# A change to a kernel

A Trainium2 kernel in raw Bass. Each change is traced through the code before it is run; then its result is given, and at the end why.

## The inputs

From the reference program:

~~~python
D_MODEL = 1024
BATCH = 1
SEQ = 512
DEPTH = 1
HEAD_DIM = 64
Q_BLOCK = 128
NSA_Q_HEADS = 8
NSA_KV_GROUPS = 2
NSA_HPG = NSA_Q_HEADS // NSA_KV_GROUPS
CMP_BLOCK = 32
CMP_STRIDE = 16
CMP_HIDDEN = 4 * HEAD_DIM
SLC_BLOCK = 64
N_SELECT = 16
N_LOCAL_FORCED = 2
WIN = 512
DIL_PATTERNS = ((128, 1), (512, 4), (2048, 16))
DIL_HPG = 4
DIL_HEADS = DIL_HPG * len(DIL_PATTERNS)
REL_BUCKETS = 32
REL_MAX_DIST = 2048
N_HEADS_TOTAL = NSA_Q_HEADS + DIL_HEADS
D_FF = 2816
EPS = 1e-6
NEG = -1e30
BIG = 1e30
NSA_Q_W = NSA_Q_HEADS * HEAD_DIM
NSA_KV_W = NSA_KV_GROUPS * HEAD_DIM
DIL_W = DIL_HEADS * HEAD_DIM
PROJ_WIDTHS = (NSA_Q_W, NSA_KV_W, NSA_KV_W, NSA_KV_W, NSA_KV_W, NSA_KV_W, NSA_KV_W,
               3 * NSA_Q_HEADS, DIL_W, DIL_W, DIL_W, D_MODEL, D_MODEL)
PROJ_WIDTH = sum(PROJ_WIDTHS)
BRANCH_A_W = NSA_Q_W
BRANCH_B_W = DIL_HPG * HEAD_DIM
kernel_name = "hybrid_nsa_dilated_macaron_block"
_drawn_inputs = setup_inputs
def setup_inputs(seed: int = 0) -> dict:
    key = jax.random.key(seed)
    ks = jax.random.split(key, 24)
    def w(k, shape, fan_in):
        return jax.random.normal(k, shape, jnp.float32) * fan_in ** -0.5
    def gain(k):
        return 1.0 + 0.05 * jax.random.normal(k, (DEPTH, D_MODEL), jnp.float32)
    L = DEPTH
    return {
        "x": jax.random.normal(ks[0], (BATCH, SEQ, D_MODEL), jnp.float32),
        "ffn1_norm_pre": gain(ks[1]),
        "ffn1_w_gu": w(ks[2], (L, D_MODEL, 2 * D_FF), D_MODEL),
        "ffn1_w_down": w(ks[3], (L, D_FF, D_MODEL), D_FF),
        "ffn1_norm_post": gain(ks[4]),
        "mix_norm_pre": gain(ks[5]),
        "w_in": w(ks[6], (L, D_MODEL, PROJ_WIDTH), D_MODEL),
        "cmp_pos_k": 0.1 * jax.random.normal(ks[7], (L, CMP_BLOCK, HEAD_DIM), jnp.float32),
        "cmp_w1_k": w(ks[8], (L, CMP_BLOCK * HEAD_DIM, CMP_HIDDEN), CMP_BLOCK * HEAD_DIM),
        "cmp_w2_k": w(ks[9], (L, CMP_HIDDEN, HEAD_DIM), CMP_HIDDEN),
        "cmp_pos_v": 0.1 * jax.random.normal(ks[10], (L, CMP_BLOCK, HEAD_DIM), jnp.float32),
        "cmp_w1_v": w(ks[11], (L, CMP_BLOCK * HEAD_DIM, CMP_HIDDEN), CMP_BLOCK * HEAD_DIM),
        "cmp_w2_v": w(ks[12], (L, CMP_HIDDEN, HEAD_DIM), CMP_HIDDEN),
        "w_branch_nsa": w(ks[13], (L, BRANCH_A_W, D_MODEL), BRANCH_A_W),
        "w_branch_dil": w(ks[14], (L, BRANCH_B_W, D_MODEL), BRANCH_B_W),
        "w_out": w(ks[15], (L, D_MODEL, D_MODEL), D_MODEL),
        "mix_norm_post": gain(ks[16]),
        "ffn2_norm_pre": gain(ks[17]),
        "ffn2_w_gu": w(ks[18], (L, D_MODEL, 2 * D_FF), D_MODEL),
        "ffn2_w_down": w(ks[19], (L, D_FF, D_MODEL), D_FF),
        "ffn2_norm_post": gain(ks[20]),
        "rel_bias": 0.1 * jax.random.normal(ks[21], (REL_BUCKETS, N_HEADS_TOTAL), jnp.float32),
    }
def setup_inputs(seed=0):
    import zlib
    import numpy as np
    out = dict(_drawn_inputs(seed))
    spreads = {}
    factors = {'cmp_pos_k': 5.941, 'ffn2_norm_post': 3.745}
    for name, (base, spread) in spreads.items():
        noise = np.random.default_rng([zlib.crc32(name.encode()), seed]).standard_normal(out[name].shape)
        drawn = base * np.exp(spread * noise) if base else spread * noise
        out[name] = __import__('jax').numpy.asarray(drawn.astype(out[name].dtype))
    for name, factor in factors.items():
        out[name] = (out[name] * factor).astype(out[name].dtype)
    return out
~~~

## The kernel

This version passes the check below. Parts that the changes do not touch are left out, as marked.

~~~python
import itertools
import math
import concourse.bass as bass
import numpy as np
from concourse import mybir
F32 = mybir.dt.float32
F32R = mybir.dt.float32r
ALU = mybir.AluOpType
ACT = mybir.ActivationFunctionType
AX_X = mybir.AxisListType.X
P = 128
S, D, F = 512, 1024, 2816
NT = S // P
KD = D // P
KF = F // P
HD = 64
NSA_H, NSA_G, HPG = 8, 2, 4
DIL_H, SLOTS = 12, 4
CB, CS = 32, 16
NCMP = (S - CB) // CS + 1
CPAD = 32
# ... lines 22 to 36 left out
CMP_W = 1024
# ... lines 38 to 43 left out
TAB_W = D2_AT + D12_W
assert TAB_W == 5 * S
CMP_ZERO = CB - 1 + CS * (CPAD - 1)
W = 2048
UP, DOWN = KF, KF // 2
FFN1 = 0
PROJ = FFN1 + UP + DOWN
NPROJ, NV, NCOMP = 10, 4, 4
MIX = PROJ + NPROJ
GATE = MIX + NV + NCOMP
NGATE = 8
BDIL = GATE + NGATE
BNSA = BDIL + 1
# ... lines 57 to 65 stand in the diff
def bucket(d):
    d = np.maximum(d, 0)
    exact = BUCKETS // 2
# ... lines 69 to 88 left out
    for first, end, step in ((NSA_AT, CMP_AT, 1), (CMP_AT, D0_AT, 1), (D0_AT, D1_AT, 1), (D1_AT, D2_AT, 1), (D2_AT, TAB_W, 4)):
# ... lines 90 to 110 left out
def place(row):
    kind, h, t, _ = row
    b, half = int(kind == "w"), h // HPG
# ... lines 114 to 116 left out
def layer_kernel(nc, x, g1_pre, w1_gu, w1_down, g1_post, gm_pre, w_in, pos_k, cw1_k, cw2_k,
# ... lines 118 to 123 left out
    K = 1024
    ARENA = 207 * K
    base = (nc.sbuf_base + 31) // 32 * 32
# ... lines 127 to 132 left out
    ring_raw = at("ring_raw", 48 * K, [2, W])
    ring_hi = at("ring_hi", 64 * K, [2, W], F32R)
    ring_lo = at("ring_lo", 80 * K, [2, W], F32R)
    R = 96 * K
# ... lines 137 to 169 left out
    hid_row = at("hid_row", R + 89 * K, [2, 2, P])
    gates_row = at("gates_row", R + 96 * K, [S])
    vc_diag = at("vc_diag", R + 100 * K + 128, [NSA_G, HPG * HD])
# ... lines 173 to 221 left out
    kc_pad = small("kc_pad", [2 * NSA_G, CPAD])
    ps = nc.alloc_psum_tensor("ps", [P, 8, S], F32)
    vec_dram = nc.dram_tensor("bias_by_distance", [20, TAB_W], F32, kind="Internal").ap()
# ... lines 225 to 228 left out
    rep_c = nc.dram_tensor("bias_rows_compressed", [CPAD, NSA_H, CMP_W], F32, kind="Internal").ap()
# ... lines 230 to 232 left out
    sem = lambda name: nc.alloc_semaphore(name)
    raw_loaded = [sem("raw_loaded0"), sem("raw_loaded1")]
    hi_half, g1_loaded = sem("hi_half"), sem("g1_loaded")
    o_ready, w_half = sem("o_ready"), sem("w_half")
    g_scaled, up_scaled = sem("g_scaled"), sem("up_scaled")
    hi_ready, lo_ready, w_used = sem("hi_ready"), sem("lo_ready"), sem("w_used")
# ... lines 239 to 243 left out
    act_read, dve_read = sem("act_read"), sem("dve_read")
# ... lines 245 to 257 left out
    hid_ready, c2_done, kc_ready = sem("hid_ready"), sem("c2_done"), sem("kc_ready")
    stack_ready, gates_exp = sem("stack_ready"), sem("gates_exp")
    hidT_done, hidT_ready, g_row_ready, gT_done = sem("hidT_done"), sem("hidT_ready"), sem("g_row_ready"), sem("gT_done")
    s_done, s_biased, p_ready, pT_done, pT_ready, o_read = (
        sem("s_done"), sem("s_biased"), sem("p_ready"), sem("pT_done"), sem("pT_ready"), sem("o_read"))
# ... lines 263 to 279 left out
    heads2 = lambda ap: ap.rearrange("p (a b) -> p a b", b=HD)
    by_k = lambda ap: ap.rearrange("(k p) c -> p k c", p=P)
    MODES = ((0, 0), (0, 1), (1, 0))
    ring = (ring_hi, ring_lo)
    xn = (xn_hi, xn_lo)
    hT = (hT_hi, hT_lo)
# ... lines 286 to 294 left out
    def stats_of(u):
        return stat_dil if u < NDU else stat_nsa
# ... lines 297 to 303 stand in the diff
    def v_of(i, t):
        return v_nat[:, t, 256 * i:256 * i + 256] if i < 2 else v_all[:, t, 256 * (i - 2):256 * (i - 1)]
    def y_event(p, j):
        if j < 2 * NT - 1:
            return y_done, (2 * NT - 1) * p + j + 1
        return w_used, (PROJ, FFN2, STEPS)[p]
# ... lines 310 to 312 left out
    def b_event(m):
        return (b_done, m + 1) if m < KD - 1 else (w_used, BDIL + 1)
    def a_event(m):
        return (a_done, m + 1 - m // 4) if m % 4 < 3 else (w_used, BNSA + m // 4 + 1)
    ALL = DIL + CMP + NSA
    NU = len(ALL)
    block = nc.Block()
    with block:
        @block.sync
        def _(sp):
            for t in range(NT):
                sp.dma_start(x_tok[:, t, :], x[t * P:t * P + P, :]).then_inc(x_loaded[t], 16)
            def load(i, c, first, second):
                if not (isinstance(i, int) and 2 * i + c < 2):
                    sp.wait_ge(lo_ready, 2 * i + (c - 1))
                for dst, src in (first, second):
                    sp.dma_start(dst, src).then_inc(raw_loaded[c % 2], 16)
# ... lines 330 to 340 left out
            def load_cols(n, w, c0):
                v = view(n, 256)
                src = by_k(w[:, c0:c0 + 256])
# ... lines 344 to 347 left out
            def load_ffn(w_gu, w_down, base):
                for u in range(2):
                    load_up(w_gu, base, 0, u)
                with sp.Fori(1, UP // 2) as i:
                    for u in range(2):
                        load_up(w_gu, base, i, u)
                load_down(w_down, base + UP, 0, 0)
                with sp.Fori(0, (DOWN - 1) // 2) as i:
                    for u in range(1, 3):
                        load_down(w_down, base + UP, i, u)
# ... lines 358 to 361 left out
            load_two(PROJ + 3, w_in, KSLC, KWIN)
            for i in range(3):
# ... lines 364 to 377 stand in the diff
            v = view(BDIL, D)
            load(0, BDIL, (v[:, 0, :], w_bd[0:P, :]), (v[:, 1, :], w_bd[P:2 * P, :]))
            for i in range(2):
                v, src = view(BNSA + i, S), by_k(w_bn[:, i * S:i * S + S])
                load(0, BNSA + i, (v[:, 0:2, :], src[:, 0:2, :]), (v[:, 2:4, :], src[:, 2:4, :]))
            for i in range(4):
                v = view(OUT + i, D)
                load(0, OUT + i, (v[:, 0, :], w_out[2 * i * P:(2 * i + 1) * P, :]),
                     (v[:, 1, :], w_out[(2 * i + 1) * P:(2 * i + 2) * P, :]))
            load_ffn(w2_gu, w2_down, FFN2)
            for j in range(2 * NT):
                t, cols = j // 2, slice(j % 2 * S, j % 2 * S + S)
# ... lines 390 to 393 left out
        def _(pool):
# ... lines 395 to 398 left out
            pool.affine_select(out=ident[:, :], in_=ident[:, :], compare_op=ALU.not_equal, fill=1.0,
                               base=0, pattern=[[-1, P]], channel_multiplier=1).then_inc(consts, 1)
            pool.affine_select(out=valid[:, :], in_=valid[:, :], compare_op=ALU.is_ge, fill=0.0,
                               base=-(CB - 1), pattern=[[0, 1]], channel_multiplier=1).then_inc(consts, 1)
            pool.wait_ge(consts, 5)
            pool.tensor_tensor(stack[:, 0:HD], ident[:, 0:HD], ident[:, HD:P], ALU.add).then_inc(stack_ready, 1)
            pool.tensor_tensor(stack[0:48, HD:HD + 24], ident[0:48, 0:24], ident[0:48, 24:48], ALU.add).then_inc(stack_ready, 1)
            pool.dma_start(tab[0:20, :], rel).then_inc(small_loaded, 16)
            pool.memset(bias_vec[0:20, :], MASKED).then_inc(vec_filled, 1)
            def load_gain(g):
                pool.dma_start(gain_rows[:, :], bass.AP(tensor=g.tensor, offset=0, ap=[[0, P], [1, D]])).then_inc(gain_loaded, 16)
# ... lines 410 to 419 left out
            for dst, head, at0 in ((rep_n, 0, NSA_AT), (rep_d0, NSA_H, D0_AT), (rep_d1, NSA_H + SLOTS, D1_AT),
                                   (rep_d2, NSA_H + 2 * SLOTS, D2_AT), (rep_c, 0, CMP_AT)):
                rows, heads, width = dst.shape
                src = bass.AP(tensor=vec_dram.tensor, offset=head * TAB_W + at0,
                              ap=[[0, rows], [TAB_W, heads], [1, width]])
                pool.dma_start(dst, src).then_inc(rows_stored, 16)
# ... lines 426 to 431 left out
            pool.wait_ge(w_used, PROJ)
            pool.dma_start(wg_raw[:, :, :], by_k(w_in[:, GN:GN + 24])).then_inc(wg_loaded, 16)
            for dst, w2 in ((w2k[:, :, 0, :], cw2_k), (w2k[:, :, 1, :], cw2_k), (w2v[:, :, :], cw2_v)):
                pool.dma_start(dst, w2.rearrange("(c p) d -> p c d", p=P)).then_inc(w2_loaded, 16)
# ... lines 436 to 438 left out
            for g in range(NSA_G):
                for h in range(HPG):
                    src = bass.AP(tensor=rep_c.tensor, offset=(g * HPG + h) * CMP_W + CMP_ZERO - (CB - 1),
                                  ap=[[NSA_H * CMP_W - CS, CPAD], [1, S]])
                    pool.dma_start(bias_cT[h * CPAD:(h + 1) * CPAD, g, :], src).then_inc(cmp_loaded, 16)
            pool.wait_ge(dve_read, 3)
            for i, pair in enumerate((pair_k, pair_v)):
                for g in range(NSA_G):
                    src = kv4[g * HD:g * HD + HD, i, :]
                    pool.dma_start(pair[0:HD, g, :], src).then_inc(pairs_loaded[i], 16)
                    pool.dma_start(pair[HD:P, g, 0:S - 1], src[:, 1:S]).then_inc(pairs_loaded[i], 16)
            pool.wait_ge(act_read, PAIR_PROJ + 2)
            pool.wait_ge(dve_read, NPROJ + 2)
# ... lines 452 to 454 left out
            def add_half(pair, half):
                pool.wait_ge(o_nsa_read, 2 * pair + half + 1)
                for b in range(2):
# ... lines 458 to 468 left out
                    pool.wait_ge(branch_added, 4 * pair + 2 * half + b + 1)
# ... lines 470 to 488 left out
            for g in range(3):
                for r in range(4):
                    c = e_n[:, 0, r, :] if g == 0 else c_p[:, r, g - 1, :]
                    pool.tensor_tensor(o_dil[:, g, r, :, :], o_dil[:, g, r, :, :],
                                       c.unsqueeze(2).broadcast_to([P, SLOTS, HD]), ALU.mult).then_inc(odil_scaled, 1)
            for pair in range(1, HPG):
                for half in range(2):
                    add_half(pair, half)
# ... lines 497 to 501 left out
        def _(act):
            def hi(i, c, paired=False):
# ... lines 504 to 510 stand in the diff
                if paired:
# ... lines 512 to 518 stand in the diff
                act.wait_ge(w_used, n - 1)
                for h in range(2):
                    hi_half_of(n, h, paired)
            def root():
                act.activation(sd[:, :], x_ss[:, :], ACT.Sqrt, scale=1.0 / D, bias=eps[:, :]).then_inc(sd_ready, 1)
            def warm_root():
                act.wait_ge(consts, 5)
                act.activation(warm[:, :], eps[:, :], ACT.Sqrt, scale=1.0 / D, bias=eps[:, :])
            def hi_x(r, m):
                act.wait_ge(xT_done, KD * r + m + 1)
                act.activation(xn_hi[:, m, :], ps[:, X_BANKS[r][m], :], ACT.Copy,
# ... lines 530 to 553 left out
            def ffn(base, pair0, h0, p):
                def up(i, u):
                    act.wait_ge(g_scaled, 2 * i + (h0 + u + 1))
                    act.activation(silu_g[:, u, :], silu_g[:, u, :], ACT.Silu).then_inc(act_read, 1)
# ... lines 558 to 560 left out
                    act.activation(hT_hi[:, bass.ds(i * (2 * S) + u * S, S)], h_f32[:, u, :], ACT.Copy).then_inc(hhi_ready, 1)
# ... lines 562 to 595 left out
            hi(0, PROJ + 1, paired=True)
            for m in range(KD):
                hi_x(1, m)
            square_x(1)
            hi(0, PROJ + 2)
# ... lines 601 to 607 stand in the diff
                    act.activation(wg[:, :, 0:24], wg_raw[:, :, :], ACT.Copy).then_inc(wg_hi_ready, 1)
# ... lines 609 to 633 stand in the diff
                                           ps[:, 6, P:2 * P].rearrange("p (c g n) -> p g c n", g=NSA_G, n=CPAD)[:, g].unsqueeze(2)
                                           .broadcast_to([P, 2, HPG, CPAD]), ACT.Silu)
                    e.then_inc(hidT_ready, 1)
# ... lines 637 to 654 left out
            def take_o(u):
                act.wait_ge(pv_done, u + 1)
                _, j, r0, _ = ALL[u][0]
                rows = len(ALL[u])
                act.activation(o_dil[:, j // SLOTS, r0:r0 + rows, j % SLOTS, :],
# ... lines 660 to 665 stand in the diff
                    act.activation(gates_row[0:48, :], ps[0:48, 7, :], ACT.Copy).then_inc(g_row_ready, 1)
                if u == 8:
# ... lines 668 to 675 left out
            hi(0, GATE + 1)
            for i in range(NGATE):
                n = GATE + i
                act.wait_ge(gates_scaled, i + 1)
                both = sig[:, 2 * i:2 * i + 2, :].rearrange("p a b -> p (a b)")
                act.activation(both, both, ACT.Sigmoid).then_inc(act_read, 1)
                hi(0, n + 2)
                if i == 4:
                    for c in range(2):
                        act.wait_ge(yd_summed, 3 * (c + 1))
                        act.activation(yd_hi[:, c, :], yd[:, c, :], ACT.Copy).then_inc(ydhi_ready, 1)
                if i == 6:
                    for c in range(4):
                        act.wait_ge(ynT_done, c + 1)
                        act.activation(yn_hi[:, c, :], ps[:, 4 + c, :], ACT.Copy).then_inc(ynhi_ready, 1)
            hi(0, BDIL + 2)
            for i in range(2):
                for m in range(4 * i, 4 * i + 4):
                    act.wait_ge(merged, m + 1)
                    act.activation(xn_hi[:, m, :], mrg[:, m % 2, 1, :], ACT.Copy).then_inc(mhi_ready, 1)
# ... lines 696 to 698 left out
            hi_halves(FFN2)
            take_y(1)
            hi(0, FFN2 + 1)
# ... lines 702 to 704 left out
            ffn(FFN2, PAIR_FFN2, UP, 2)
        @block.vector
        def _(dve):
            chained = [0]
            def chain(instruction):
                chained[0] += 1
                instruction.then_inc(dve_chain, 1)
# ... lines 712 to 719 stand in the diff
                    e = dve.tensor_tensor(dst, src, f32(r), ALU.subtract)
                e.then_inc(lo_ready, 1)
            def lo_half_of(n, h, count, paired=False):
                dve.wait_ge(*((hi_ready, n + 1) if h else (hi_half, count)))
                if paired:
# ... lines 725 to 734 stand in the diff
                dve.reciprocal(rstd[:, :], sd[:, :]).then_inc(rstd_ready, 1)
                dve.wait_ge(rb_ready, i + 1)
# ... lines 737 to 740 left out
            def add_y(p):
# ... lines 742 to 747 left out
                def add(t, c):
                    cols = slice(c * S, c * S + S)
# ... lines 750 to 764 left out
            def ffn(base, pair0, h0, p):
                def up(i, u):
                    first = isinstance(i, int) and 2 * i + u < 2
                    slot = (base + u) % 2
                    dve.wait_ge(w_used, 2 * i + (base + u + 1))
# ... lines 770 to 775 left out
                    dve.wait_ge(act_read, 2 * i + (pair0 + u + 1))
# ... lines 777 to 809 left out
            lo_half_of(0, 0, 1).then_inc(w_half, 1)
            lo_x(0, 1)
            lo_x(0, 2)
            lo_half_of(0, 1, 1).then_inc(lo_ready, 1)
# ... lines 814 to 832 left out
            def take(dst, n, scale, strided):
                for c in range(2):
                    to, of, by = dst[:, c, :], ps[:, 2 * (n % 2) + c, :], rb[:, :]
                    if strided:
                        to = to.rearrange("p (r l) -> p l r", r=4)
                        of, by = of.rearrange("p (l r) -> p l r", r=4), by.rearrange("p (l r) -> p l r", r=4)
                    e = dve.scalar_tensor_tensor(out=to, in0=of, scalar=scale, in1=by, op0=ALU.mult, op1=ALU.mult)
                e.then_inc(dve_read, 1)
            def blocks(i, pair):
# ... lines 842 to 847 left out
                for g in range(NSA_G):
                    src = pair[:, g, :].rearrange("p (n l) -> p l n", l=CS)
                    for half in range(2):
                        dst = blk[:, 8 * half:8 * half + 8, g * CPAD:g * CPAD + NCMP]
                        e = dve.tensor_tensor(dst, src[:, 0:CS:2, half:half + NCMP],
                                              posT[:, i, 8 * half:8 * half + 8].unsqueeze(2).broadcast_to([P, 8, NCMP]),
                                              ALU.add)
                    e.then_inc(blk_ready, 1)
# ... lines 856 to 861 stand in the diff
                    take(kv4[:, 2 * (i - 2):2 * (i - 2) + 2, :], n, 1.0, False)
                elif i < 7:
# ... lines 864 to 870 stand in the diff
                    dve.tensor_tensor(wg[:, :, 24:48], wg_raw[:, :, :], f32(wg[:, :, 0:24]), ALU.subtract).then_inc(wg_lo_ready, 1)
                if i in (5, 7):
                    blocks((i - 5) // 2, pair_k if i == 5 else pair_v)
                if i in (6, 8):
# ... lines 875 to 900 stand in the diff
                    return bias_d0[:, h, DIL_KEYS - P * len(keys):DIL_KEYS]
                if kind == "d12":
                    return bias_d12[:, h - SLOTS, :]
                return bias_n[:, h, S - P * len(keys):S]
            def add_bias(u):
# ... lines 906 to 908 left out
                if NDU <= u < N0:
                    t = u - NDU
                    sc = ps[:, u % 4, 0:256]
                    chain(dve.tensor_reduce(nm_c[:, t % 2, :], sc.rearrange("p (h n) -> p h n", n=CPAD), AX_X, ALU.min))
                    dve.tensor_tensor(s_sb[:, u % 2, 0:256].rearrange("p (g h n) -> p h g n", g=NSA_G, n=CPAD),
                                      sc.rearrange("p (h g n) -> p h g n", g=NSA_G, n=CPAD),
                                      nm_c[:, t % 2, :].rearrange("p (h g) -> p h g", g=NSA_G).unsqueeze(3)
                                      .broadcast_to([P, HPG, NSA_G, CPAD]), ALU.subtract).then_inc(s_biased, 1)
# ... lines 917 to 951 left out
            def take_half(pair, half):
# ... lines 953 to 967 left out
                if pair:
                    dve.wait_ge(branch_added, 4 * (pair - 1) + 2 * half + 2)
                dve.tensor_tensor(heads2(o_tmp[:, half, :]), heads2(ps[:, 6 + half, :]),
                                  f.unsqueeze(2).broadcast_to([P, 8, HD]), ALU.mult).then_inc(o_nsa_read, 1)
# ... lines 972 to 1025 left out
            for i in range(NGATE):
                n = GATE + i
                dve.wait_ge(w_used, n + 1)
                if i == 4:
                    dve.wait_ge(branch_added, 4 * HPG)
# ... lines 1031 to 1035 left out
                if i == 3:
                    for c in range(2):
                        for g in range(3):
                            dve.wait_ge(ydT_done, 3 * c + g + 1)
                            src = ps[:, 4 + (3 * c + g) % 4, :]
                            if g == 0:
                                dve.tensor_copy(yd[:, c, :], src).then_inc(yd_summed, 1)
                            else:
                                dve.wait_ge(yd_summed, 3 * c + g)
                                dst = yd[:, c, :].rearrange("p (l r) -> p r l", r=4)
# ... lines 1046 to 1056 left out
            for m in range(KD):
                if m == 4:
                    lo(0, BDIL + 1)
                dve.wait_ge(act_read, PAIR_GATE + 4 + m // 2 + 1)
                dve.wait_ge(*b_event(m))
                dve.tensor_tensor(sig[:, KD + m, :], sig[:, KD + m, :], ps[:, 4 + m % 4, :], ALU.mult).then_inc(b_gated, 1)
            lo(0, BDIL + 2)
            for m in range(KD):
# ... lines 1065 to 1072 left out
                    dve.tensor_tensor(xn_lo[:, done, :], mrg[:, done % 2, 1, :], f32(xn_hi[:, done, :]),
                                      ALU.subtract).then_inc(mlo_ready, 1)
                if m % 4 == 3:
# ... lines 1076 to 1082 stand in the diff
                if m == 3:
                    lo(0, FFN2 + 1)
            ffn(FFN2, PAIR_FFN2, UP, 2)
        @block.tensor
        def _(pe):
            def part(kind, slot, k0, width):
                return ring[kind][:, slot, k0:k0 + width]
            def cols_step(slot, norm=None, between={}, pair=None, half=None):
                for k in range(KD):
                    if k in between:
                        between[k]()
                    if norm is not None:
                        pe.wait_ge(*xlo_event(norm, k))
                    if half is not None and k == KD // 2:
                        pe.wait_ge(*half)
                    for c in range(2):
                        for i, (a, b) in enumerate(MODES):
                            e = pe.matmul(ps[:, 2 * (slot if pair is None else pair) + c, :], part(a, slot, k * 256 + c * P, P), xn[b][:, k, :],
                                          start=(k == 0 and i == 0), stop=(k == KD - 1 and i == 2))
                e.then_inc(w_used, 1)
# ... lines 1103 to 1136 left out
            def ffn(base, h0, p):
                def up(i, u):
                    if p == 0 and isinstance(i, int) and 2 * i + u == 0:
                        pe.wait_ge(w_half, 1)
                    else:
                        pe.wait_ge(lo_ready, 2 * i + (base + u + 1))
                    if not (isinstance(i, int) and 2 * i + u < 2):
                        pe.wait_ge(up_scaled, 2 * i + (h0 + u - 1))
                    norm, between, half = None, {}, None
                    if isinstance(i, int) and i == 0:
                        if u == 0:
                            norm = p
                            between = transpose_rest(p) if p else {2: lambda: transpose_x(0, 6), 3: lambda: transpose_x(0, 7),
                                                                   5: transpose_gains}
# ... lines 1151 to 1157 stand in the diff
                    for t in (2, 3, 0, 1) if n == 0 else range(NT):
                        if n == 0 and t == 0:
                            pe.wait_ge(up_scaled, h0 + UP)
                        for c in range(2):
                            j = 2 * t + c
# ... lines 1163 to 1169 stand in the diff
                                e.then_inc(y_done, 1)
                    e.then_inc(w_used, 1)
                for u in range(2):
# ... lines 1173 to 1195 left out
            def proj(i, u):
                pe.wait_ge(lo_ready, 2 * i + (PROJ + u + 1))
                first = isinstance(i, int) and i == 0
                if not first:
                    pe.wait_ge(dve_read, 2 * i + (u - 1))
                cols_step((PROJ + u) % 2, 1 if first and u == 0 else None,
                          ({6: lambda: spread_rstd(1, 7)} if u else transpose_rest(1)) if first else {})
            for u in range(2):
                proj(0, u)
            with pe.Fori(1, NPROJ // 2) as i:
# ... lines 1206 to 1212 stand in the diff
                    pe.wait_ge(blo_ready, kv + 1)
# ... lines 1214 to 1222 stand in the diff
                pe.wait_ge(hid_ready, kv + 1)
                if kv == 0:
                    pe.wait_ge(stack_ready, 2)
                else:
                    pe.wait_ge(hidT_ready, 1)
                for c in range(2):
                    e = pe.matmul(ps[:, 6, (2 * kv + c) * 64:(2 * kv + c) * 64 + 64], hid_row[:, kv, c, :], stack[:, 0:64],
                                  start=True, stop=True)
                e.then_inc(hidT_done, 1)
            def second_layer():
                pe.wait_ge(w2_loaded, 48)
                pe.wait_ge(hidT_ready, 2)
                for c in range(2):
                    pe.matmul(ps[:, 6, 256:320], w2k[:, c, :, :].rearrange("p a b -> p (a b)"), hid_k[:, c, :],
                              start=(c == 0), stop=(c == 1))
                for g in range(NSA_G):
                    for c in range(2):
                        e = pe.matmul(ps[:, 6, 3 * P + g * HD:3 * P + g * HD + HD],
# ... lines 1241 to 1269 stand in the diff
                    return 0, 0
                return (HD, 0) if (kind, t) == ("w", 2) else (0, HD)
            def operands(row):
                before, after = widen(row)
                kind, h, t, keys = row
                if kind[0] == "d":
                    rows = slice((h % 2) * HD, (h % 2) * HD + HD)
                    q = qd[rows, h // 2, t * P:t * P + P]
                    k = kd[rows, h // 2, keys[0] * P:(keys[-1] + 1) * P]
                    v = [v_all[:, x, 256 + h * HD:256 + h * HD + HD + after] for x in keys]
                else:
                    g = h // HPG
                    rows = slice(g * HD, g * HD + HD)
                    q = qn[rows, h % HPG, t * P:t * P + P]
                    k = kv4[rows, 2 + (kind == "w"), keys[0] * P:(keys[-1] + 1) * P]
                    c0 = (kind == "w") * P + g * HD
                    v = [v_all[:, x, c0 - before:c0 + HD + after] for x in keys]
                return q, k, v
            def scores(u):
                if u >= 4:
                    pe.wait_ge(s_biased, u - 2)
                if NDU <= u < N0:
                    for t in (u - NDU, u - NDU + 1):
                        tokens = slice(t * P, t * P + P)
                        bank = (NDU + t) % 4
                        by_group = ps[:, bank, 0:256].rearrange("p (h g n) -> p g h n", g=NSA_G, n=CPAD)
                        for g in range(NSA_G):
                            pe.matmul(by_group[:, g], bias_cT[:, g, tokens], ident[:, :], start=(g == 0), stop=False,
                                      skip_group_check=True)
                        for h in range(HPG):
                            e = pe.matmul(ps[:, bank, 64 * h:64 * h + P], qn[:, h, tokens],
                                          kc_pad[:, :, :].rearrange("p g n -> p (g n)"), start=False, stop=True, skip_group_check=True)
                        e.then_inc(s_done, 1)
                    return
                c0 = 0
                for i in range(len(ALL[u])):
                    c1 = c0 + P * len(ALL[u][i][3])
                    for half in range(2):
                        q, k, _ = operands(ALL[u + half][i])
                        e = pe.matmul(ps[:, (u + half) % 4, c0:c1], q, k, start=True, stop=True)
                        if i == len(ALL[u]) - 1:
                            e.then_inc(s_done, 1)
                    c0 = c1
# ... lines 1313 to 1325 left out
            def values(u):
# ... lines 1327 to 1339 left out
                for i, row in enumerate(ALL[u]):
                    _, _, v = operands(row)
                    if u < NDU:
                        bank, o0 = 6 + u % 2, i * HD
                    else:
                        bank, o0 = 7 - row[2] % 2, place(row) * HD
                    before, after = widen(row)
                    for j, vj in enumerate(v):
                        e = pe.matmul(ps[:, bank, o0 - before:o0 + HD + after], pT_sb[:, u % 2, x * P:x * P + P], vj,
# ... lines 1349 to 1351 left out
            def attend(i):
                if 2 <= i < NU + 2:
                    transposes(i - 2)
                u = i - 3
# ... lines 1356 to 1361 stand in the diff
                        pe.wait_ge(v_loaded, 16)
                    if u == N0:
                        pe.wait_ge(yc_ready, NT)
                    if u >= N0 + 10 and (u - N0) % 10 in (0, 6):
                        pe.wait_ge(o_nsa_read, (u - N0) // 10 * 2 - 1 + (u - N0) % 10 // 6)
                    values(u)
            def gate_step(i, between={}):
# ... lines 1369 to 1375 stand in the diff
                    e = pe.matmul(ps[0:24, 7, :], wg[:, k, 0:24], xn_lo[:, k, :], start=False, stop=(k == KD - 1),
# ... lines 1377 to 1392 stand in the diff
                    pe.wait_ge(cmp_loaded, 16 * NSA_H)
                    pe.wait_ge(gates_ready, 1)
                if i >= 4 and i % 2 == 0:
                    scores(i)
# ... lines 1397 to 1404 left out
            pe.wait_ge(o_nsa_read, 2 * HPG)
# ... lines 1406 to 1418 left out
            pe.wait_ge(branch_added, 4 * HPG)
# ... lines 1420 to 1426 left out
            pe.wait_ge(lo_ready, BDIL + 1)
            pe.wait_ge(ydlo_ready, 2)
            pe.wait_ge(ynlo_ready, 4)
            ydp, ynp = (yd_hi, yd_lo), (yn_hi, yn_lo)
            for m in range(KD):
                if m >= 4:
# ... lines 1433 to 1439 stand in the diff
            for m in range(KD):
                n = BNSA + m // 4
                if m % 4 == 0:
                    pe.wait_ge(lo_ready, n + 1)
                if m >= 4:
# ... lines 1445 to 1451 stand in the diff
            for i in range(4):
                n = OUT + i
                pe.wait_ge(lo_ready, n + 1)
                pe.wait_ge(mlo_ready, 2 * i + 2)
                for t in (2, 3, 0, 1) if i == 0 else range(NT):
                    if i == 0 and t == 0:
                        pe.wait_ge(a_gated, KD)
                    for c in range(2):
# ... lines 1460 to 1466 stand in the diff
                e.then_inc(w_used, 1)
            renew_x(2, 0)
            ffn(FFN2, UP, 2)
# ... lines 1470 to 1483 left out
        args.append(nc.dram_tensor(name, a.shape, mybir.dt.from_np(a.dtype), kind="ExternalInput").ap())
# ... lines 1485 to 1488 left out
~~~

## The check

Each version is built for the chip and then run in the instruction-level simulator with its race detector on. The run must end, and the outputs must be finite and agree with the reference within bounds. A version can fail by a data race, a semaphore race, a deadlock, NaN or inf, wrong values, a read of memory that it has not written, or a refusal by the build. The simulator fills memory that was never written with NaN and refuses most reads of bytes that still belong to an earlier tile.

## Change 1, to the kernel above

~~~diff
--- before.py
+++ after.py
@@ -57,9 +57,11 @@
 OUT = BNSA + 2
 FFN2 = OUT + 4
 STEPS = FFN2 + UP + DOWN
-V_STEP = (0, 2, 4, 7)
-C_STEP = (1, 3, 5, 6)
-V_BANK = (2, 0, 2, 2)
+MIX_LOADS = (("c", 0), ("v", 0), ("v", 1), ("c", 1), ("v", 2), ("c", 2), ("v", 3), ("c", 3))
+MIX_ENDS = (("c", 0), ("v", 0), ("c", 1), ("v", 1), ("c", 2), ("v", 2), ("c", 3), ("v", 3))
+V_BANK = ((2, 3), (0, 1), (2, 3), (7, 4))
+def ring_slot(n):
+    return (n + (n >= GATE or n in (MIX + 4, MIX + 5))) % 2
 PAIR_PROJ = UP
 PAIR_GATE = PAIR_PROJ + NV
 PAIR_FFN2 = PAIR_GATE + NGATE
@@ -297,7 +299,7 @@
     def paired_views(dst, c):
         out = []
         for h in range(2):
-            to = dst[:, c % 2, :].rearrange("p (k h g d) -> p k h g d", h=2, g=2, d=HD)[:, :, h]
+            to = dst[:, ring_slot(c), :].rearrange("p (k h g d) -> p k h g d", h=2, g=2, d=HD)[:, :, h]
             of = ring_raw[:, c % 2, :].rearrange("p (k g h d) -> p k g h d", h=2, g=2, d=HD)[:, :, :, h]
             out.append((to, of))
         return out
@@ -364,14 +366,12 @@
                 load_cols(PROJ + 4 + i, w_in, QD + 256 * i)
             for i in range(3):
                 load_cols(PROJ + 7 + i, w_in, KDL + 256 * i)
-            for step in range(NV + NCOMP):
-                if step in C_STEP:
-                    i = C_STEP.index(step)
+            for step, (kind, i) in enumerate(MIX_LOADS):
+                if kind == "c":
                     load_cols(MIX + step, (cw1_k, cw1_v)[i // 2][(i % 2) * D:(i % 2) * D + D, :], 0)
-                elif step == V_STEP[2]:
+                elif i == 2:
                     load_two(MIX + step, w_in, VSLC, VWIN)
                 else:
-                    i = V_STEP.index(step)
                     load_cols(MIX + step, w_in, VDL + (256 * (i + 1) if i < 2 else 0))
             for i in range(NGATE):
                 load_cols(GATE + i, w_in, GA + 256 * i)
@@ -504,7 +504,7 @@
                 act.wait_ge(raw_loaded[c % 2], 32 * i + 32 * (c // 2 + 1))
                 if not (isinstance(i, int) and 2 * i + c < 2):
                     act.wait_ge(w_used, 2 * i + (c - 1))
-                for dst, src in paired_views(ring_hi, c) if paired else [(ring_hi[:, c % 2, :], ring_raw[:, c % 2, :])]:
+                for dst, src in paired_views(ring_hi, c) if paired else [(ring_hi[:, ring_slot(c), :], ring_raw[:, c % 2, :])]:
                     e = act.activation(dst, src, ACT.Copy)
                 e.then_inc(hi_ready, 1)
             def hi_half_of(n, h, paired=False):
@@ -512,7 +512,7 @@
                     dst, src = paired_views(ring_hi, n)[h]
                 else:
                     half = slice(h * (W // 2), (h + 1) * (W // 2))
-                    dst, src = ring_hi[:, n % 2, half], ring_raw[:, n % 2, half]
+                    dst, src = ring_hi[:, ring_slot(n), half], ring_raw[:, n % 2, half]
                 act.activation(dst, src, ACT.Copy).then_inc(hi_ready if h else hi_half, 1)
             def hi_halves(n, paired=False):
                 act.wait_ge(raw_loaded[n % 2], 32 * (n // 2 + 1))
@@ -601,7 +601,9 @@
             root()
             for i in range(NPROJ):
                 n = PROJ + i
-                if i:
+                if i == NPROJ - 1:
+                    hi_halves(n + 2)
+                elif i:
                     hi(0, n + 2)
                 if i == 1:
                     act.wait_ge(wg_loaded, 16)
@@ -609,25 +611,22 @@
                 if i in (6, 8):
                     act.wait_ge(blk_ready, 2 if i == 6 else 4)
                     act.activation((kb if i == 6 else vb)[:, :, 0:64], blk[:, :, :], ACT.Copy).then_inc(bhi_ready, 1)
-            for step in range(NV + NCOMP):
-                n = MIX + step
-                act.wait_ge(w_used, n + 1)
-                if n + 2 <= GATE:
-                    hi_halves(n + 2)
-                if step in V_STEP:
-                    i = V_STEP.index(step)
+            for step, (kind, i) in enumerate(MIX_ENDS):
+                act.wait_ge(w_used, MIX + step + 1)
+                if (kind, i) in (("c", 1), ("c", 3)):
+                    act.activation(hid_row[:, i // 2, :, :].rearrange("p c j -> p (c j)"), ps[:, 4 + i // 2, 0:256],
+                                   ACT.Copy).then_inc(hid_ready, 1)
+                if MIX + step + 2 <= GATE:
+                    hi_halves(MIX + step + 2)
+                if kind == "v":
                     for t in range(2):
-                        e = act.activation(v_of(i, t), ps[:, V_BANK[i], t * 256:t * 256 + 256],
+                        e = act.activation(v_of(i, t), ps[:, V_BANK[i][0], t * 256:t * 256 + 256],
                                            ACT.Copy, scale=rstd[:, t:t + 1])
                     e.then_inc(act_read, 1)
-                if step in (C_STEP[1], C_STEP[3]):
-                    kv = C_STEP.index(step) // 2
-                    act.activation(hid_row[:, kv, :, :].rearrange("p c j -> p (c j)"), ps[:, 4 + kv, 0:256],
-                                   ACT.Copy).then_inc(hid_ready, 1)
-                if step == V_STEP[2]:
+                if (kind, i) == ("c", 2):
                     act.wait_ge(hidT_done, 1)
                     act.activation(hid_k[:, :, :].rearrange("p c n -> p (c n)"), ps[:, 6, 0:P], ACT.Silu).then_inc(hidT_ready, 1)
-                if step == C_STEP[3]:
+                if (kind, i) == ("c", 3):
                     act.wait_ge(hidT_done, 2)
                     for g in range(NSA_G):
                         e = act.activation(hid_v[:, :, g, :, :],
@@ -660,6 +659,15 @@
                                heads2(ps[:, 6 + u % 2, 0:HD * rows]), ACT.Copy).then_inc(o_read, 1)
             for u in range(NU):
                 exps(u)
+                if u == 1:
+                    act.wait_ge(c2_done, 1)
+                    for g in range(NSA_G):
+                        rows = slice(g * HD, g * HD + HD)
+                        act.activation(kc_pad[rows, g, :], ps[rows, 6, 256 + g * CPAD:256 + g * CPAD + CPAD], ACT.Copy)
+                    for h in range(HPG):
+                        rows = slice(h * CPAD, (h + 1) * CPAD)
+                        e = act.activation(vc_diag[rows, :, h * HD:h * HD + HD], heads2(ps[rows, 6, 3 * P:4 * P]), ACT.Copy)
+                    e.then_inc(kc_ready, 1)
                 if u == 2:
                     act.wait_ge(gn_done, 1)
                     act.wait_ge(v_stored, 16)
@@ -712,8 +720,8 @@
                 dve.wait_ge(dve_chain, chained[0])
             def lo(i, c, paired=False):
                 dve.wait_ge(hi_ready, 2 * i + (c + 1))
-                whole = [(ring_lo[:, c % 2, :], ring_raw[:, c % 2, :])]
-                rounded = [ring_hi[:, c % 2, :]]
+                whole = [(ring_lo[:, ring_slot(c), :], ring_raw[:, c % 2, :])]
+                rounded = [ring_hi[:, ring_slot(c), :]]
                 if paired:
                     whole, rounded = paired_views(ring_lo, c), [dst for dst, _ in paired_views(ring_hi, c)]
                 for (dst, src), r in zip(whole, rounded):
@@ -725,10 +733,10 @@
                     (dst, src), r = paired_views(ring_lo, n)[h], paired_views(ring_hi, n)[h][0]
                 else:
                     half = slice(h * (W // 2), (h + 1) * (W // 2))
-                    dst, src, r = ring_lo[:, n % 2, half], ring_raw[:, n % 2, half], ring_hi[:, n % 2, half]
+                    dst, src, r = ring_lo[:, ring_slot(n), half], ring_raw[:, n % 2, half], ring_hi[:, ring_slot(n), half]
                 return dve.tensor_tensor(dst, src, f32(r), ALU.subtract)
             def lo_halves(n, count, paired=False):
-                lo_half_of(n, 0, count, paired)
+                lo_half_of(n, 0, count, paired).then_inc(w_half, 1)
                 lo_half_of(n, 1, count, paired).then_inc(lo_ready, 1)
             def invert(i):
                 dve.wait_ge(sd_ready, i + 1)
@@ -856,6 +864,8 @@
             for i in range(NPROJ):
                 n = PROJ + i
                 dve.wait_ge(w_used, n + 1)
+                if i == NPROJ - 1:
+                    lo_halves(n + 2, 3)
                 if i < 2:
                     take(qn[:, 2 * i:2 * i + 2, :], n, -SCALE, False)
                 elif i < 4:
@@ -864,7 +874,7 @@
                     take(qd[:, 2 * (i - 4):2 * (i - 4) + 2, :], n, -SCALE, i > 4)
                 else:
                     take(kd[:, 2 * (i - 7):2 * (i - 7) + 2, :], n, 1.0, i > 7)
-                if i:
+                if 0 < i < NPROJ - 1:
                     lo(0, n + 2)
                 if i == 1:
                     dve.wait_ge(wg_hi_ready, 1)
@@ -875,26 +885,15 @@
                     b = kb if i == 6 else vb
                     dve.wait_ge(bhi_ready, (i - 4) // 2)
                     dve.tensor_tensor(b[:, :, 64:P], blk[:, :, :], f32(b[:, :, 0:64]), ALU.subtract).then_inc(blo_ready, 1)
-            for step in range(NV + NCOMP):
-                n = MIX + step
-                dve.wait_ge(w_used, n + 1)
-                if step in V_STEP:
-                    i = V_STEP.index(step)
+            for step, (kind, i) in enumerate(MIX_ENDS):
+                dve.wait_ge(w_used, MIX + step + 1)
+                if MIX + step + 2 <= GATE:
+                    lo_halves(MIX + step + 2, step + 4)
+                if kind == "v":
                     for t in (2, 3):
-                        e = dve.tensor_scalar(v_of(i, t), ps[:, V_BANK[i] + 1, (t - 2) * 256:(t - 1) * 256],
+                        e = dve.tensor_scalar(v_of(i, t), ps[:, V_BANK[i][1], (t - 2) * 256:(t - 1) * 256],
                                               rstd[:, t:t + 1], None, ALU.mult)
                     e.then_inc(dve_read, 1)
-                if n + 2 <= GATE:
-                    lo_halves(n + 2, step + 3)
-                if step == C_STEP[3]:
-                    dve.wait_ge(c2_done, 1)
-                    for g in range(NSA_G):
-                        rows = slice(g * HD, g * HD + HD)
-                        dve.tensor_copy(kc_pad[rows, g, :], ps[rows, 6, 256 + g * CPAD:256 + g * CPAD + CPAD])
-                    for h in range(HPG):
-                        rows = slice(h * CPAD, (h + 1) * CPAD)
-                        e = dve.tensor_copy(vc_diag[rows, :, h * HD:h * HD + HD], heads2(ps[rows, 6, 3 * P:4 * P]))
-                    e.then_inc(kc_ready, 1)
             def bias_of(row):
                 kind, h, t, keys = row
                 if kind == "d0":
@@ -1076,7 +1075,7 @@
                     lo(0, BNSA + m // 4 + 2)
             lo(0, OUT + 2)
             lo(0, OUT + 3)
-            lo_halves(FFN2, 2 + 2 * NV)
+            lo_halves(FFN2, 3 + 2 * NV)
             add_y(1)
             for m in range(KD):
                 lo_x(2, m)
@@ -1151,7 +1150,7 @@
                             half = None if p else (lo_ready, 1)
                         else:
                             between = {6: lambda: spread_rstd(p, 7)} if p else {4: lambda: spread_rstd(0, 7)}
-                    cols_step((base + u) % 2, norm, between, half=half)
+                    cols_step(ring_slot(base + u), norm, between, (base + u) % 2, half)
                 def down(n):
                     n0 = base + UP + n
                     pe.wait_ge(lo_ready, n0 + 1)
@@ -1163,7 +1162,7 @@
                             for kk in range(2):
                                 tokens = slice((2 * n + kk) * S + t * P, (2 * n + kk) * S + t * P + P)
                                 for q, (a, b) in enumerate(MODES):
-                                    e = pe.matmul(ps[:, j, :], hT[b][:, tokens], part(a, n0 % 2, kk * D + c * S, S),
+                                    e = pe.matmul(ps[:, j, :], hT[b][:, tokens], part(a, ring_slot(n0), kk * D + c * S, S),
                                                   start=(n == 0 and kk == 0 and q == 0), stop=(n == DOWN - 1 and kk == 1 and q == 2),
                                                   skip_group_check=True)
                             if n == DOWN - 1 and j < 2 * NT - 1:
@@ -1206,7 +1205,7 @@
                 for u in range(2):
                     proj(i, u)
             def compress(i):
-                n = MIX + C_STEP[i]
+                n = MIX + MIX_LOADS.index(("c", i))
                 pe.wait_ge(lo_ready, n + 1)
                 kv = i // 2
                 if i % 2 == 0:
@@ -1214,9 +1213,9 @@
                 both = (kb, vb)[kv]
                 for l in range(8):
                     at_l = 8 * (i % 2) + l
-                    pe.matmul(ps[:, 4 + kv, 0:256], both[:, at_l, :], part(0, n % 2, l * 256, 256),
+                    pe.matmul(ps[:, 4 + kv, 0:256], both[:, at_l, :], part(0, ring_slot(n), l * 256, 256),
                               start=(i % 2 == 0 and l == 0), stop=False, skip_group_check=True)
-                    e = pe.matmul(ps[0:64, 4 + kv, 0:256], both[:, at_l, 0:64], part(1, n % 2, l * 256, 256),
+                    e = pe.matmul(ps[0:64, 4 + kv, 0:256], both[:, at_l, 0:64], part(1, ring_slot(n), l * 256, 256),
                                   start=False, stop=(i % 2 == 1 and l == 7), skip_group_check=True)
                 e.then_inc(w_used, 1)
             def turn_hidden(kv):
@@ -1241,29 +1240,30 @@
                                       hid_v[:, c, g, :, :].rearrange("p a b -> p (a b)"), w2v[:, c, :], start=(c == 0), stop=(c == 1))
                 e.then_inc(c2_done, 1)
             def v_step(i, between={}):
-                step = V_STEP[i]
-                n = MIX + step
-                pe.wait_ge(lo_ready, n + 1)
-                pe.wait_ge(act_read, PAIR_PROJ + (i if i == 3 else i - 1))
-                pe.wait_ge(dve_read, NPROJ + (i if i == 3 else i - 1))
+                n = MIX + MIX_LOADS.index(("v", i))
+                if i == 0:
+                    pe.wait_ge(w_half, 3)
+                else:
+                    pe.wait_ge(lo_ready, n + 1)
+                pe.wait_ge(act_read, PAIR_PROJ + i - 1)
+                pe.wait_ge(dve_read, NPROJ + i - 1)
                 for t in range(NT):
                     if t in between:
                         between[t]()
                     tokens = slice(t * P, t * P + P)
                     for k in range(KD):
+                        if i == 0 and t == 0 and k == KD // 2:
+                            pe.wait_ge(lo_ready, n + 1)
                         for q, (a, b) in enumerate(MODES):
-                            e = pe.matmul(ps[:, V_BANK[i] + t // 2, (t % 2) * 256:(t % 2) * 256 + 256],
-                                          xn[b][:, k, tokens], part(a, n % 2, k * 256, 256),
+                            e = pe.matmul(ps[:, V_BANK[i][t // 2], (t % 2) * 256:(t % 2) * 256 + 256],
+                                          xn[b][:, k, tokens], part(a, ring_slot(n), k * 256, 256),
                                           start=(k == 0 and q == 0), stop=(k == KD - 1 and q == 2))
                 e.then_inc(w_used, 1)
+            compress(0)
             v_step(0)
-            compress(0)
-            v_step(1)
-            compress(1)
-            v_step(2, {1: lambda: turn_hidden(0)})
-            compress(2)
-            compress(3)
-            v_step(3, {1: lambda: turn_hidden(1), 3: second_layer})
+            v_step(1, {2: lambda: compress(1)})
+            v_step(2, {1: lambda: turn_hidden(0), 2: lambda: compress(2)})
+            v_step(3, {2: lambda: compress(3), 3: lambda: turn_hidden(1)})
             def widen(row):
                 kind, h, t, _ = row
                 if h == DIL_H - 1 or (kind, t) == ("w", 0) or (h >= HPG and (kind, t) == ("w", 1)):
@@ -1356,6 +1356,8 @@
                 if u >= 0:
                     if 2 <= u < NDU:
                         pe.wait_ge(o_read, u - 1)
+                    if u == 0:
+                        pe.wait_ge(kc_ready, 1)
                     if u == 1:
                         pe.wait_ge(g_row_ready, 1)
                     if u == SLOTS:
@@ -1369,7 +1371,7 @@
                 pe.wait_ge(lo_ready, GATE + i + 1)
                 if i:
                     pe.wait_ge(act_read, PAIR_GATE + i - 1)
-                cols_step((GATE + i) % 2, None, between, i % 2)
+                cols_step(ring_slot(GATE + i), None, between, i % 2)
             def small_gates(ks):
                 for k in ks:
                     pe.matmul(ps[0:48, 7, :], wg[:, k, :], xn_hi[:, k, :], start=(k == 0), stop=False, skip_group_check=True)
@@ -1377,16 +1379,17 @@
                                   skip_group_check=True)
                 if KD - 1 in ks:
                     e.then_inc(gn_done, 1)
-            pe.wait_ge(dve_read, NPROJ + 2)
-            pe.wait_ge(act_read, PAIR_PROJ + 2)
+            pe.wait_ge(dve_read, NPROJ + 3)
+            pe.wait_ge(act_read, PAIR_PROJ + 3)
             scores(0)
+            scores(2)
+            second_layer()
             pe.wait_ge(dve_read, NPROJ + NV)
             pe.wait_ge(act_read, PAIR_GATE)
-            scores(2)
             pe.wait_ge(wg_lo_ready, 1)
-            small_gates(range(4))
+            small_gates(range(3))
             attend(2)
-            small_gates(range(4, KD))
+            small_gates(range(3, KD))
             for i in range(3, NU):
                 if i == NDU:
                     pe.wait_ge(kc_ready, 1)
@@ -1433,7 +1436,7 @@
                     pe.wait_ge(b_gated, m - 3)
                 for k in range(2):
                     for q, (a, b) in enumerate(MODES):
-                        e = pe.matmul(ps[:, 4 + m % 4, :], part(a, BDIL % 2, k * D + m * P, P), ydp[b][:, k, :],
+                        e = pe.matmul(ps[:, 4 + m % 4, :], part(a, ring_slot(BDIL), k * D + m * P, P), ydp[b][:, k, :],
                                       start=(k == 0 and q == 0), stop=(k == 1 and q == 2))
                 e.then_inc(b_done if m < KD - 1 else w_used, 1)
             pe.wait_ge(act_read, PAIR_FFN2)
@@ -1445,7 +1448,7 @@
                     pe.wait_ge(a_gated, m - 3)
                 for k in range(4):
                     for q, (a, b) in enumerate(MODES):
-                        e = pe.matmul(ps[:, m % 4, :], part(a, n % 2, k * S + (m % 4) * P, P), ynp[b][:, k, :],
+                        e = pe.matmul(ps[:, m % 4, :], part(a, ring_slot(n), k * S + (m % 4) * P, P), ynp[b][:, k, :],
                                       start=(k == 0 and q == 0), stop=(k == 3 and q == 2))
                 e.then_inc(a_done if m % 4 < 3 else w_used, 1)
             pe.wait_ge(b_gated, KD)
@@ -1460,7 +1463,7 @@
                         for kk in range(2):
                             k = 2 * i + kk
                             for q, (a, b) in enumerate(MODES):
-                                e = pe.matmul(ps[:, 2 * t + c, :], xn[b][:, k, t * P:t * P + P], part(a, n % 2, kk * D + c * S, S),
+                                e = pe.matmul(ps[:, 2 * t + c, :], xn[b][:, k, t * P:t * P + P], part(a, ring_slot(n), kk * D + c * S, S),
                                               start=(k == 0 and q == 0), stop=(k == KD - 1 and q == 2), skip_group_check=True)
                         if i == 3 and 2 * t + c < 2 * NT - 1:
                             e.then_inc(y_done, 1)
~~~

### Trace

1. Hunks, in order.
 - Constants: `MIX_LOADS`, `MIX_ENDS`, `V_BANK` as bank pairs, and `ring_slot(n)`.
 - `paired_views`, `hi`, `hi_half_of`, `lo`, `lo_half_of`: the rounded slot becomes `ring_slot(n)`, the raw slot stays `n % 2`.
 - SP: MIX load order.
 - ACT: load 44 in halves; MIX loop in end order; `kc_pad`/`vc_diag` copies at `u == 1`.
 - DVE: `lo_halves` increments `w_half`; load 44 in halves; counts `step + 4` and `3 + 2 * NV`; the kc block removed.
 - PE: `ring_slot` in matmuls; `compress`, `v_step`, their order and nesting; `kc_ready` wait at `u == 0`; `second_layer` after `scores(2)`; small gates split 3/5.

2. Constants. UP=22, DOWN=11, so PROJ=33, MIX=43, GATE=51, BDIL=59, BNSA=60, OUT=62, FFN2=66. Loads: 43 c0, 44 v0, 45 v1, 46 c1, 47 v2, 48 c2, 49 v3, 50 c3. Ring slots: 1,0,1,0,0,1,1,0; then 51→0, 52→1, 59→0, 60→1, 66→1.

3. Can a refill overwrite a slot still in use? `hi_halves(n)` waits `w_used >= n - 1`. Ends give c0=44, v0=45, c1=46, v1=47, c2=48, v2=49, c3=50, v3=51.
 - Load 44 (slot 0) waits 43: load 42, slot 0, is finished.
 - Load 45 (slot 1) waits 44: c0, slot 1. Load 46 (0) waits 45: v0, slot 0.
 - Load 47 (0) waits 46: c1, slot 0. Load 48 (1) waits 47: v1, slot 1.
 - Load 49 (1) waits 48: c2, slot 1. Load 50 (0) waits 49: v2, slot 0.
 - Load 51 (0) waits 50: c3, slot 0. Load 52 (1) waits 51: v3, slot 1.
 From 51 on every parity is flipped, so n and n-2 share a slot. DVE writes `ring_lo` only after `hi_half`/`hi_ready`, hence after the same wait. The permutation is exact.

4. Does the raw ring still agree? SP waits `lo_ready` for load n-2, and raw readers use `n % 2`. DVE subtracts in load order: 43 at i=8, 44 at i=9, 45 to 51 at steps 0 to 6. It agrees.

5. `hi_half` counts: earlier increments are load 0 and, by the old constant 3 at step 0, one more. Load 44 now takes 3, steps 0 to 6 take 4 to 10, FFN2 takes 11 = 3+2*4. Correct.

6. `w_half`: load 0 gives 1, PROJ's `lo_halves` gives 2 if its left-out call is that helper, load 44 gives 3. `v_step(0)` waits 3, reads k 0 to 3 (columns 0 to 1023, exactly the first half), then waits `lo_ready` 45 at k=4. If the unseen PROJ call did not count, 3 would come with load 45, which needs only w_used 44, already given by `compress(0)`. Neither case deadlocks or reads early.

7. Is the nesting live? `v_step(1)` at t=2 runs `compress(1)`: `lo_ready` 47, fed after w_used 45. `v_step(2)` needs w_used 46; at t=1 `turn_hidden(0)` needs hid_ready 1, given by ACT at w_used 46; at t=2 `compress(2)` needs load 48 after w_used 47. `v_step(3)` needs load 49 after 48; `compress(3)` load 50 after 49; `turn_hidden(1)` at t=3 needs hid_ready 2, which ACT issues at w_used 50 before its own `hidT_done` 2 wait, and hidT_ready 1 from step 4. ACT step 4 waits hidT_done 1, issued at t=1 before c2. No cycle.

8. PSUM for V. The last projections 41 and 42 use banks 2,3 and 0,1. v0 (2,3) waits dve_read 9, so take 8 is done. v1 (0,1) waits 10. v2 (2,3) waits act_read and dve_read of v0. v3 uses 7 and 4. Bank 4 was read for `hid_row`, and PE waited hid_ready 1 in `turn_hidden(0)`. Bank 7 last held `spread_rstd(1,7)`; its reader precedes `take`, which consumes `rb`, and dve_read above 10 is already awaited. Compression owns bank 4 from c0 to c1 and bank 5 from c2 to c3; no V group writes those banks between. The Trainium skill's PSUM page says a starting matmul clears the bits of its whole bank and quadrants: v3's t=3 starts in bank 4 after t=2 has ended, so nothing is still accumulating.

9. After the MIX phase: `scores(0)` and `scores(2)` write banks 0 to 3 after act_read/dve_read +3, meaning v0 to v2 are read. Small gates write bank 7 only after act_read PAIR_GATE, so ACT's v3 read is finished. Bank 4 is released by dve_read NPROJ+NV before `attend(2)`.

10. `second_layer` writes bank 6 columns 256 to 319 and 384 to 511 after hidT_ready 2, when both Silu reads are complete. ACT copies at u=1 after c2_done. Could `values(0)`, also bank 6, overtake? `if u == 0: pe.wait_ge(kc_ready, 1)` holds it. Does ACT reach u=1 without PE's `values(0)`? It needs scores 0 and 1 and their bias, all issued earlier. `take_o(0)` needs pv_done 1; its call line is left out, but the copies stand directly after `exps(1)`.

11. Are the ACT copies legal? Reads start at partitions 0, 64 and 0/32/64/96, shapes [64,32] and [32,2,64], PSUM to SBUF with Copy. ACT may read PSUM. The last one increments; ScalarE's queue is strict FIFO as the PSUM page states.
 Zero fill of `kc_pad` and `vc_diag` is in left-out lines. The removed block held only the c2_done wait, so an earlier DVE fill is ordered through many DVE semaphores ACT awaits; a Pool fill cannot be traced here.

12. Aliasing: `second_layer` now reads `hid_k`, `hid_v`, `w2k` and `w2v` while DVE and ACT may begin work on unit 0 (`s_sb`, exponentials). The addresses are left out, so no overlap can be shown. V writes move later relative to the compressions, so a V destination lying over `kb`/`vb` gets no earlier write.

13. PSUM pairs elsewhere: FFN passes pair `(base+u)%2` and half positionally in the right places; FFN2 slot 1 with pair 0 matches DVE's `slot = (base + u) % 2` banks. Gate keeps pair `i % 2`. `ring_slot` gets Python integers in each printed use, and FFN1 values lie below 47.

14. Weighing: slot, count and bank maps all close. The riskiest new access is ACT's late read of bank 6, closed by `kc_ready` at u=0. The remaining risk is a race through unseen aliases around the delayed `second_layer`. The forecast is a pass.

Verdict before the run: it passes the check (chance of passing: 77 in 100).

### Result

The version passed the check. It also gave the right result on a Trainium2 chip.

## Why change 1 passed

A near version failed with a data race:

~~~text
PsumBankConflict: PSUM bank conflict (core 0): PE WRITE(ps) and the earlier Activation READ(ps) both use PSUM bank 6, partitions 0-31, and nothing orders them: the earlier instruction is Activation instruction #176 and engine PE is only synchronized with Activation instructions through #173.
Prior Instruction I-968 : ACT Activation out=[dt.float32@vc_diag_88_set:[[512, 32], [256, 2], [1, 64]]] in=[dt.float32@ps_set+3456:[[4096, 32], [1, 128]], 0, 1, 0] func=ActivationFunctionType.Copy 
[cut]
~~~

From that version to this one:

~~~diff
--- before.py
+++ after.py
@@ -1357,4 +1357,6 @@
                     if 2 <= u < NDU:
                         pe.wait_ge(o_read, u - 1)
+                    if u == 0:
+                        pe.wait_ge(kc_ready, 1)
                     if u == 1:
                         pe.wait_ge(g_row_ready, 1)
~~~

The weak place is PSUM bank 6 at the start of attention. `second_layer` now runs after `scores(2)`, and ACT copies its result into `kc_pad` and `vc_diag` only after `exps(1)`. Meanwhile PE reaches `values(0)`, whose bank is `6 + u % 2`, again 6. What keeps PE back is `if u == 0:` with `pe.wait_ge(kc_ready, 1)`. The increment sits on the last of ACT's bank 6 copies, on an engine the Trainium skill's PSUM page calls strict FIFO.

The near version lacked those two lines; of the printed `kc_ready` waits, only the one at `i == NDU` remained, later than `values(0)`. Its message names ACT #176 reading `ps_set+3456`, which is 6 × 512 + 384: bank 6, column 384, the `heads2(ps[rows, 6, 3 * P:4 * P])` source of `vc_diag`, on partitions 0-31, so h = 0. PE was synchronized only through #173. The printed part of the message calls it only a PE write to `ps`; a wait placed directly before `values(0)` removes the fault, so that write is not earlier than `values(0)`, whose own bank is 6. The deciding rule, stated by that page and enforced by the message, is that two engines may not touch one bank and quadrant unordered, even at different columns.

The trace in hindsight. The forecast was right. Step 10 decided it: it asked whether `values(0)` could overtake ACT's copies and closed that with the `kc_ready` wait, the very lines the near version lacked. 

Recounted and holding: ring slots 1,0,1,0,0,1,1,0; `hi_half` 3, then 4 to 10, then 11; V reads before banks 2,3, 0,1 and 7,4 are rewritten. Steps 6, 8, 10, 11 and 12 leaned on left-out lines: the PROJ `lo_halves` call, the body of `spread_rstd` and the reader of its bank 7 result, the `take_o` calls, the fills of `kc_pad` and `vc_diag`, and the addresses. The pass settles the fill and alias doubts for the simulator; on the chip one right result was seen, which does not prove every ordering.

To carry over. When an evacuation moves to another engine and later in its stream, find the next matmul into that PSUM bank, at any column, and check that PE waits for the last moved read before it.
